# A change to a kernel

A Trainium2 kernel in raw Bass. Each change is traced through the code before it is run; then its result is given, and at the end why.

## The inputs

From the reference program:

~~~python
D_MODEL = 1024
BATCH = 1
SEQ = 512
DEPTH = 2
DEC_BATCH = 8
DEC_SEQ = 1
PAST_LEN = 4096
PAGE_SIZE = 128
ML_HEADS = 4
ML_DH = 128
ML_W = ML_HEADS * ML_DH
GLA_HEADS = 4
GLA_DK = 64
GLA_DV = 128
GLA_KW = GLA_HEADS * GLA_DK
GLA_VW = GLA_HEADS * GLA_DV
GLA_RANK = 16
GLA_TAU = 16.0
POOL_GROUPS = 4
POOL_GDIM = 128
POOL_W = POOL_GROUPS * POOL_GDIM
POOL_WINDOWS = (2, 4, 8, 16)
POOL_BUF = 15
N_BRANCH = 3
CHUNK = 64
D_FF = 2816
N_EXPERTS = 8
TOP_K = 2
D_FF_EXPERT = 1408
N_DENSE = (DEPTH + 1) // 2
N_MOE = DEPTH // 2
EPS = 1e-6
NEG = -1e30
IN_SPLITS = (ML_W, ML_W, ML_W, ML_HEADS, ML_HEADS, ML_W,
             GLA_KW, GLA_KW, GLA_VW, GLA_RANK, GLA_VW,
             POOL_W, N_BRANCH * D_MODEL)
D_IN = sum(IN_SPLITS)
kernel_name = 'hybrid_mlstm_gla_pool_decoder_step'
~~~

The reference program's inputs, by name, type and shape:

~~~text
x_prompt: float32 [1, 512, 1024]
x_sample: float32 [8, 1, 1024]
state_mlstm_C: float32 [2, 8, 4, 128, 128]
state_mlstm_n: float32 [2, 8, 4, 128]
state_mlstm_m: float32 [2, 8, 4]
state_gla_S: float32 [2, 8, 4, 64, 128]
state_pool_buf: float32 [2, 8, 15, 512]
norm1_g: float32 [2, 1024]
w_in: float32 [2, 1024, 7192]
mlstm_if_bias: float32 [2, 2, 4]
mlstm_norm_g: float32 [2, 512]
gla_gate_w: float32 [2, 16, 256]
gla_gate_b: float32 [2, 256]
gla_norm_g: float32 [2, 512]
pool_w: float32 [2, 4, 128, 128]
pool_scale: float32 [2, 512]
w_branch: float32 [2, 3, 512, 1024]
w_out: float32 [2, 1024, 1024]
norm2_g: float32 [2, 1024]
ffn_wg: float32 [1, 1024, 2816]
ffn_wu: float32 [1, 1024, 2816]
ffn_wd: float32 [1, 2816, 1024]
router_w: float32 [1, 1024, 8]
moe_wg: float32 [1, 8, 1024, 1408]
moe_wu: float32 [1, 8, 1024, 1408]
moe_wd: float32 [1, 8, 1408, 1024]
final_norm_g: float32 [1024]
~~~

## The kernel

This version passes the check below. Parts that the changes do not touch are left out, as marked.

~~~python
from contextlib import ExitStack
import numpy as np
import concourse.bass as bass
from concourse import mybir
F32 = mybir.dt.float32
F32R = mybir.dt.float32r
ALU = mybir.AluOpType
ACT = mybir.ActivationFunctionType
AX = mybir.AxisListType
P = 128
DEPTH = 2
D = 1024
KT = D // P
NP_TOK, NS_TOK = 512, 8
T = NP_TOK + NS_TOK
HALF = T // 2
TT = NP_TOK // P
H = 4
# ... lines 19 to 30 left out
ZEROS = SLOTS * D // P // 25
EPS = 1e-6
MASKED = -1e30
Z_SMALL, Z_GK, Z_GQ, Z_GV, Z_Q, Z_K, Z_V, Z_PU, Z_MO = 0, 1, 3, 5, 9, 13, 17, 21, 25
N_GATES = 2 * H + 3 * KT
N_QKVU = Z_MO - Z_Q
N_FILL = N_QKVU + N_GATES
S_BRANCH = Z_MO + N_GATES
S_OUT = S_BRANCH + KT // 2 * 3
S_MIX = S_OUT + KT
S_DOWN = 2 * F_TILES
S_FFN = S_DOWN + F_TILES
S_JOB = 3 * FE_TILES
LAYER1 = S_MIX + S_FFN
ROUTER = LAYER1 + S_MIX
MOE0 = ROUTER + 1
N_SLABS = MOE0 + E * S_JOB
O_BRANCH = Z_MO + N_GATES
O_OUT = O_BRANCH + KT // 2 * 6
O_MIX = O_OUT + KT
O_DOWN = 2 * F_TILES
O_FFN = O_DOWN + KT
O_LAYER1 = O_MIX + O_FFN
O_ROUTER = O_LAYER1 + O_MIX
RAW = 4
SPL = 3
FF_TILES = 6
FF_TURN = 2 * FF_TILES
# ... lines 59 to 64 stand in the diff
N_CONST = C_HM + 2
V_N1, V_N2, V_ML, V_GLA, V_GB, V_PS, V_FN, N_VEC = 0, 8, 16, 20, 24, 26, 30, 38
class Steps:
    def __init__(self, sem, **phases):
        self.sem, self.end, n = sem, {}, 0
# ... lines 70 to 73 left out
    def after(self, name, rep=0):
# ... lines 75 to 79 left out
    before = sum(place(m) == place(n) for m in range(n + 1))
# ... lines 81 to 92 left out
def branch_out(k):
    return O_BRANCH + k - 2 * H
def decoder(nc, slabs, x_in, vectors, if_bias, gate_w, pool_w, consts, ml_m0, ml_n0, ml_C0,
# ... lines 96 to 100 left out
    def sem(name):
        return ctx.enter_context(nc.semaphore(name))
    ps = ctx.enter_context(nc.psum_tensor("ps", [P, 8, 512], F32))
    slots = nc.dram_tensor("token_slots", (SLOTS, D), F32).ap()
# ... lines 105 to 127 left out
    br = sb("br", [P, 12, T], where=mix)
# ... lines 129 to 204 left out
    br_hi = sb("br_hi", [P, 12, T], F32R, where=late)
    br_lo = sb("br_lo", [P, 12, T], F32R, where=late)
    mixed = sb("mixed", [P, KT, T], where=late)
    gs = sb("gs", [P, GATE_PLACES, T], where=late)
    gt = sb("gt", [P, T], where=late)
# ... lines 210 to 224 left out
    second = sb("second", [P, 5, D], where=moe)
    first = sb("first", [P, 5, D], where=moe)
    rows_in = sb("rows_in", [P, D], where=moe)
    rest_in = sb("rest_in", [P, D // 4], where=moe)
    sb("beside_rest", [P, 3 * D // 4], where=moe)
    gain_row = sb("gain_row", [P, D], where=moe)
    xt = sb("xt", [P, 5, D], where=moe)
    yt = sb("yt", [P, 2, D], where=moe)
# ... lines 233 to 269 left out
    first_out_done = sem("first_out_done")
    emptied = [sem("emptied0"), sem("emptied1")]
# ... lines 272 to 283 left out
        sem(n) for n in ("st_S", "st_C", "st_nm", "st_Cs", "st_ns", "st_Ss", "st_pu", "st_y", "st_keep"))
# ... lines 285 to 288 left out
    rows = Steps(sem("rows"), gates=2, abs=2, exp=1, ln=1, logf=1, b=1, a=1, M=1, m=2, enm=1,
# ... lines 290 to 296 left out
    pool_phases = {"ext": 1}
    for gi in range(4):
        pool_phases[f"w{gi}"] = 3 * (gi + 1) + 5
        pool_phases[f"mm{gi}"] = 1
        pool_phases[f"y{gi}"] = 1
# ... lines 302 to 308 stand in the diff
    gate_in = [sem(f"gate_in{i}") for i in range(GATE_PLACES)]
    sig_ready, act_hi, act_lo = sem("sig_ready"), sem("act_hi"), sem("act_lo")
    rt = Steps(sem("routing"), logits=1, turn=1, lt=2, cmp=2, tie=1, rank=1, sum=1, picks=3, mask=1,
               counted=1, pass1=1, pass2=1, pass3=1, ends=1, first=1, base=1, slot=1, prod=1, sumslot=1,
               index=1, past=1, expert=1, tables=3)
# ... lines 314 to 333 left out
    def evac(o, j=0):
        return emptied[o % 2], j * FF_TILES + (o // 2 + 1)
# ... lines 336 to 339 left out
    def qkvu(i):
        return ((q, k, v)[i // H][:, i % H] if i < 3 * H else br[:, 8 + i - 3 * H])
    def gate_back(l, k):
        at = N_GATES * l + k
        return at % GATE_PLACES, (gate_in[at % GATE_PLACES], 16 * (at // GATE_PLACES + 1))
    def gate_kept(l, k):
        return gate_stored[k % 2], 16 * (N_GATES // 2 * l + k // 2 + 1)
    def split_whole(n, j=0):
        return lo_ready, rests(n, j)
    def out_ps(o):
        return ps[:, 2 * (o % 2):2 * (o % 2) + 2, 0:HALF]
# ... lines 351 to 364 left out
    def halves(ap):
        return ap.rearrange("p (a b) -> p a b", a=2)
# ... lines 367 to 371 left out
    def _(sp):
        sp.dma_start(vec[:], vectors).then_inc(vectors_in, 16)
        def load(n):
# ... lines 375 to 377 left out
            l, i = divmod(n - 6 - Z_MO, LAYER1)
            if 0 <= i < N_GATES:
                sp.wait_ge(*evac(l * O_LAYER1 + Z_MO + i))
                sp.dma_start(gates_kept[l, i], sq[:, i % 2]).then_inc(gate_stored[i % 2], 16)
        turns_from = S_MIX + 2 * FF_REST
        for i in range(2):
            half = slice(i * KT // 2, (i + 1) * KT // 2)
            sp.dma_start(x[:, half], x_in[:, half]).then_inc(x_in_half[i], 16)
# ... lines 386 to 416 left out
    def _(pool):
        steps = [0]
        def step(ins):
            ins.then_inc(po.sem, 1)
            steps[0] += 1
            pool.wait_ge(po.sem, steps[0])
        def pool_average(l, gi):
            w, tt_op = WINDOWS[gi], nc.gpsimd.tensor_tensor
            src, shift = br[:, 8 + gi, 0:NP_TOK], 1
            for level in range(gi + 1):
                to = pa[:, level % 2]
                step(tt_op(to[:, shift:], src[:, shift:], src[:, 0:NP_TOK - shift], ALU.add))
                step(nc.gpsimd.tensor_copy(to[:, 0:shift], src[:, 0:shift]))
                src, shift = to, 2 * shift
# ... lines 431 to 434 left out
            step(tt_op(pd[:, 0:NP_TOK], pd[:, 0:NP_TOK], br[:, 8 + gi, 0:NP_TOK], ALU.subtract))
            half = w // 2
            while half:
                step(tt_op(ext[:, gi, :, 16 - half:], ext[:, gi, :, 16 - half:],
                           ext[:, gi, :, 16 - 2 * half:16 - half], ALU.add))
                half //= 2
            step(nc.gpsimd.tensor_scalar(pred[:], ext[:, gi, :, 15], 1.0 / w, None, ALU.mult))
            step(tt_op(pd[:, NP_TOK:T], pred[:], br[:, 8 + gi, NP_TOK:T], ALU.subtract))
            steps[0] += 2
            pool.wait_ge(po.sem, po.after(f"y{gi}", l))
        for l in range(DEPTH):
            if l > 0:
                pool.wait_ge(*evac(O_LAYER1 - 1))
                pool.wait_ge(*evac(O_LAYER1 - 2))
# ... lines 449 to 465 left out
            for i in range(2):
                pool.wait_ge(*evac(l * O_LAYER1 + Z_MO - 1 - i))
            pool.dma_start(pool_u[l], br[:, 8:12, NP_TOK - POOL_BUF:T]).then_inc(st_pu, 16)
            pool.wait_ge(pool_loaded, 32 * (l + 1))
            steps[0] = po.total * l
            step(nc.gpsimd.tensor_copy(ext[:, :, :, POOL_BUF], br[:, 8:12, NP_TOK:T]))
# ... lines 472 to 490 left out
                    pool.dma_start(Cs[:, (h + 1) % 2], ml_C0[l, h + 1]).then_inc(C_in[(h + 1) % 2], 16)
                pool.wait_ge(ds.sem, ds.after("h", i))
                pool.dma_start(C_s[l, h], Cs[:, h % 2]).then_inc(st_Cs, 16)
            pool.dma_start(n_s[l], n_s0[:]).then_inc(st_ns, 16)
            pool.wait_ge(st_Cs, 16 * H * (l + 1))
# ... lines 496 to 511 stand in the diff
                        pool.wait_ge(gated, 2 * H * l + before + 1)
                    else:
                        pool.wait_ge(*evac(l * O_LAYER1 + branch_out(before)))
                pool.wait_ge(*gate_kept(l, k))
                at, back = gate_back(l, k)
                pool.dma_start(gs[:, at], gates_kept[l, k]).then_inc(back[0], 16)
            if l == 0:
                for k in range(N_GATES - 2, N_GATES):
                    pool.wait_ge(*evac(branch_out(k)))
# ... lines 521 to 526 left out
        def load_rows(first):
            pool.dma_start(rows_in[:], slots[bass.ds(first, P)]).then_inc(rows_loaded, 16)
            for b in range(4):
                pool.dma_start(rest_in[REST * b:REST * (b + 1)],
                               slots[bass.ds(first + P, REST), D // 4 * b:D // 4 * (b + 1)]).then_inc(
# ... lines 532 to 550 left out
        def rows_back(to, k, i, landed):
            rws = slice(0, tile_rows(i))
            pool.indirect_dma_start(to[rws, i], None, slots,
# ... lines 554 to 574 left out
    def _(act):
        def split_hi(n, j=0):
            act.wait_ge(arrived[place(n)], arrivals(n, j))
            if n >= SPL:
                act.wait_ge(slab_done, j * turn(n) + (n - SPL + 1))
            nc.scalar.activation(w_hi[:, n % SPL], raw[:, place(n)], ACT.Copy).then_inc(hi_ready, 1)
        def out_done(n):
            act.wait_ge(slab_done, n + 1)
# ... lines 583 to 591 left out
        def norm(r):
            act.wait_ge(ssq_ready, r + 1)
            nc.scalar.activation(halves(rs[:, 0]), ps[:, 4:6, 0:HALF], ACT.Ln, bias=eps,
                                 scale=1.0 / D).then_inc(rs_steps, 1)
            act.wait_ge(rs_steps, 2 * r + 1)
            nc.scalar.activation(rs[:, 0], rs[:, 0], ACT.Exp, scale=-0.5).then_inc(rs_steps, 1)
        def inputs(l, nb, ob):
            for i in range(Z_Q):
                n, o = nb + i, ob + i
                if i != 1:
                    split_hi(n + 2)
                if i == 0:
                    split_hi(n + 3)
# ... lines 605 to 611 left out
        def gla(l):
            act.wait_ge(g.sem, g.after("loga_pe", l))
            for j in range(2):
                nc.scalar.activation(halves(la[:, j]), ps[:, 4 + 2 * j:6 + 2 * j, 0:HALF], ACT.Identity,
                                     bias=vec[:, l, V_GB + j:V_GB + j + 1]).then_inc(g.sem, 1)
            fill(2)
            act.wait_ge(g.sem, g.after("abs", l))
            nc.scalar.activation(dec[:], dec[:], ACT.Exp, scale=-1.0).then_inc(g.sem, 1)
            act.wait_ge(rows.sem, rows.after("abs", l))
# ... lines 621 to 629 stand in the diff
            nc.scalar.activation(ge[:, 0], mid, ACT.Exp, scale=1.0 / 16).then_inc(g.sem, 1)
            nc.scalar.activation(ge[:, 1], end, ACT.Exp, scale=1.0 / 16).then_inc(g.sem, 1)
            nc.scalar.activation(ea[:], la[:, :, NP_TOK:T], ACT.Exp, scale=1.0 / 16).then_inc(g.sem, 1)
            act.wait_ge(g.sem, g.after("clip", l) + 3)
            nc.scalar.activation(dec[:, :, 0:NP_TOK], la[:, :, 0:NP_TOK], ACT.Exp,
# ... lines 635 to 647 left out
            for tt in range(TT):
# ... lines 649 to 651 left out
                nc.scalar.activation(br[:, 4:8, token_tile(tt)],
# ... lines 653 to 661 left out
        def mlstm(l):
            act.wait_ge(rows.sem, rows.after("sdiff", l))
            nc.scalar.activation(w3[:], w3[:], ACT.Exp).then_inc(rows.sem, 1)
            fill(4)
            for h in range(H):
                rep = H * l + h
                at = lambda name: act.wait_ge(ml.sem, ml.after(name, rep))
# ... lines 669 to 675 stand in the diff
                                         bias=acol[:, tt, h:h + 1]).then_inc(ml.sem, 1)
                for tt in range(TT - 1):
# ... lines 678 to 684 stand in the diff
                                     ACT.Copy).then_inc(ml.sem, 1)
                at("cst")
                nc.scalar.activation(den[:], ps[:, 7], ACT.Abs).then_inc(ml.sem, 1)
                fill(2)
                pool_out(l, h)
# ... lines 690 to 693 left out
        def pool_out(l, gi):
            act.wait_ge(po.sem, po.after(f"mm{gi}", l))
            act.wait_ge(st_pu, 16 * (l + 1))
            nc.scalar.activation(halves(br[:, 8 + gi]), ps[:, 4:6, 0:HALF], ACT.Copy,
                                 scale=vec[:, l, V_PS + gi:V_PS + gi + 1]).then_inc(po.sem, 1)
        def head_norm(l):
            act.wait_ge(ds.sem, ds.after("h", H * l + H - 1))
            for t in range(9):
                if t < 8:
                    i = 8 * l + t
                    if t >= 2:
                        act.wait_ge(hn_ssq, i - 1)
                    nc.scalar.activation(q[:, t % 2], br[:, t], ACT.Square).then_inc(hn_sq, 1)
# ... lines 707 to 711 left out
                if t > 0:
                    b, i = (t - 1) % 2, 8 * l + t - 1
                    act.wait_ge(hn_ssq, i + 1)
                    nc.scalar.activation(halves(mixed[:, t - 1]), ps[:, 4 + 2 * b:6 + 2 * b, 0:HALF],
                                         ACT.Ln, bias=eps, scale=1.0 / P).then_inc(hn_ln, 1)
            act.wait_ge(hn_ln, 8 * (l + 1))
# ... lines 718 to 723 stand in the diff
                fills[0] += 1
                if half or i >= N_FILL:
                    continue
                split_hi(fills[1] * LAYER1 + Z_Q + i + 2)
                if i > 0:
                    fill_out(fills[1], i - 1)
        def fill_out(l, i):
            n, o = l * LAYER1 + Z_Q + i, l * O_LAYER1 + Z_Q + i
# ... lines 732 to 734 left out
            out_done(n)
            if gate >= 2:
                act.wait_ge(*gate_kept(l, gate - 2))
            nc.scalar.activation(halves(sq[:, gate % 2]), out_ps(o), ACT.Copy).then_inc(emptied[o % 2], 1)
        def filled(l):
            fill(2 * N_FILL - fills[0])
            fill_out(l, N_FILL - 1)
        def gate_sigmoid(l, k):
            act.wait_ge(gate_scaled, N_GATES * l + k + 1)
            at = gate_back(l, k)[0]
            if H <= k < 2 * H:
                to = mixed[:, k - H]
            else:
                to = gs[:, at]
            nc.scalar.activation(to, gs[:, at], ACT.Sigmoid).then_inc(gate_sig, 1)
# ... lines 750 to 763 stand in the diff
                for kk in (2 * mp, 2 * mp + 1):
# ... lines 765 to 771 stand in the diff
                    if k < N_GATES:
                        gate_sigmoid(l, k)
            mixed_high(KT // 2 - 1)
            for m in range(KT):
                split_hi(nb + S_OUT + m + 2)
                if m < 2:
                    act.wait_ge(*gate_kept(l, N_GATES - 2 + m))
                gained_hi(2 * l + 1, m, evac(ob + O_OUT + m))
# ... lines 780 to 784 left out
        def hidden_tiles(nf, of, j, tiles):
            for t in range(tiles):
                split_hi(nf + 2 * t + 2, j)
                act.wait_ge(act_scaled, j * FF_TILES + (t + 1))
                nc.scalar.activation(sig[:], af[:, t % 2], ACT.Sigmoid).then_inc(sig_ready, 1)
                split_hi(nf + 2 * t + 3, j)
                act.wait_ge(*evac(of + 2 * t + 1, j))
                nc.scalar.activation(hidden(a_hi, j, t), af[:, t % 2], ACT.Copy).then_inc(act_hi, 1)
        def feed_forward(nf, of):
# ... lines 794 to 798 left out
            for s in range(F_TILES):
                split_hi(nf + S_DOWN + s + 2)
                while m < KT and (F_TILES * (m + 1) - 1) // 8 == s:
                    gained_hi(2, m, evac(of + O_DOWN + m))
# ... lines 803 to 809 left out
        def turned(i, to, of, ready):
            rws = tile_rows(i)
            act.wait_ge(of, i + 1)
            nc.scalar.activation(to[0:rws, i].rearrange("p (a d) -> p a d", a=2),
                                 ps[0:rws, pair(i):pair(i) + 2], ACT.Copy).then_inc(ready, 1)
        def routing():
            split_hi(ROUTER + 2)
            split_hi(MOE0 + 2)
# ... lines 818 to 820 left out
            for rws, tiles in own_rows:
                nc.scalar.activation(rs_col[rws, tiles], ps[rws, 3, tiles], ACT.Ln,
                                     bias=eps[rws], scale=1.0 / D).then_inc(rs_col_steps, 1)
# ... lines 824 to 831 left out
        def expert_pass(j):
            s0, f0 = MOE0, j * FE_TILES
            last = FE_TILES - 1
            for f in range(FE_TILES):
                if f > 1:
                    split_hi(s0 + gate_slab(f) + 2, j)
                elif f == 0:
                    nc.scalar.activation(msig[0:1, 0:1], eps[0:1], ACT.Sigmoid).then_inc(table_loaded, 1)
                    split_hi(s0 + gate_slab(f) + 3, j)
# ... lines 841 to 844 left out
                if f > 1:
                    split_hi(s0 + gate_slab(f) + 3, j)
                if f == 0:
                    split_hi(s0 + down_slab(0), j)
                elif f < last:
                    split_hi(s0 + down_slab(f - 1) + 2, j)
                act.wait_ge(m_act, f0 + (f + 1))
                nc.scalar.activation(ma_parts[:, f % 2, 0:CAP], ma[:, f % 2], ACT.Copy).then_inc(m_hi, 1)
                if f == 0:
                    split_hi(s0 + down_slab(0) + 1, j)
            split_hi(s0 + down_slab(last - 1) + 2, j)
            gathered_hi(j + 1, 1)
            gathered_hi(j + 1, 0)
            split_hi(s0 + down_slab(last) + 2, j)
            split_hi(s0 + 2, j + 1)
# ... lines 860 to 864 left out
        def last_norm():
            for i in range(6):
                if i < 5:
# ... lines 868 to 872 left out
                    nc.scalar.activation(rst[rws, i:i + 1], ssq[rws, i:i + 1], ACT.Sqrt, bias=eps[rws],
                                         scale=1.0 / D).then_inc(fin_root, 1)
# ... lines 875 to 879 left out
        fills = [0, 0]
        act.wait_ge(vectors_in, 16)
        split_hi(0)
        for kk in range(KT):
            gained_hi(0, kk, (x_in_half[kk // 4], 16))
        split_hi(1)
# ... lines 886 to 888 left out
        for l in range(DEPTH):
            nb, ob = l * LAYER1, l * O_LAYER1
            inputs(l, nb, ob)
            fills[:] = 0, l
            gla(l)
# ... lines 894 to 900 stand in the diff
            else:
                routing()
                act.wait_ge(rt.sem, rt.after("tables"))
                passes_act = act.value_load(jt[:, NJ:NJ + 1], min_val=E, max_val=PASSES)
                gathered_hi(0, 1)
# ... lines 906 to 911 left out
    def _(dve):
        tt_op = nc.vector.tensor_tensor
        ts_op = nc.vector.tensor_scalar
        stt_op = nc.vector.scalar_tensor_tensor
        def split_lo(n, j=0):
            dve.wait_ge(hi_ready, j * turn(n) + (n + 1))
            tt_op(w_lo[:, n % SPL], raw[:, place(n)], w_hi[:, n % SPL].bitcast(F32),
                  ALU.subtract).then_inc(lo_ready, 1)
        def out_done(n):
            dve.wait_ge(slab_done, n + 1)
        def gained_lo(r, kk):
            dve.wait_ge(h_hi_ready, 8 * r + kk + 1)
            stt_op(h_lo[:, kk], x[:, kk], gain_of(r)[:, kk:kk + 1], h_hi[:, kk].bitcast(F32), ALU.mult,
                   ALU.subtract).then_inc(h_lo_ready, 1)
# ... lines 926 to 933 left out
        def inputs(l, nb, ob):
            for i in range(Z_Q):
                n, o = nb + i, ob + i
                if i != 1:
                    split_lo(n + 2)
                out_done(n)
                if i == Z_SMALL:
                    for first, buf in ((0, row_i), (32, row_f)):
                        nc.vector.tensor_copy(halves(buf[:]), out_ps(o)[first:first + H]).then_inc(small_copied, 1)
                    nc.vector.tensor_copy(halves(glr[:]), out_ps(o)[64:80]).then_inc(emptied[o % 2], 1)
                    split_lo(nb + 3)
                    dve.wait_ge(rs_steps, 4 * l + 2)
                    dve.wait_ge(small_copied, 2 * (l + 1))
                    dve.wait_ge(*evac(o))
                    for n_rows, buf in ((H, row_i), (H, row_f), (16, glr)):
                        tt_op(buf[:], buf[:], rs[0:n_rows, 0], ALU.mult).then_inc(small_scaled, 1)
                for first, last, buf, at, scale in ((Z_GK, Z_GQ, gk, 0, None), (Z_GQ, Z_GV, gq, 0, DK ** -0.5),
                                                    (Z_GV, Z_Q, gv, 0, None)):
                    if first <= i < last:
                        to = halves(buf[:, at + i - first])
                        if scale is None:
                            ins = tt_op(to, out_ps(o), halves(rs[:, 0]), ALU.mult)
                        else:
                            ins = stt_op(to, out_ps(o), scale, halves(rs[:, 0]), ALU.mult, ALU.mult)
                        ins.then_inc(emptied[o % 2], 1)
        def gla(l):
            at = lambda name, more=0: dve.wait_ge(g.sem, g.after(name, l) + more)
            inc = lambda ins: ins.then_inc(g.sem, 1)
            at("y")
            inc(stt_op(dec[:], la[:], -1.0, la[:], ALU.mult, ALU.max))
            inc(ts_op(la[:], la[:], 0.0, None, ALU.min))
            rows_gates(l)
# ... lines 966 to 977 stand in the diff
                    c = tt * P + P // 2 - 1
                    inc(ts_op(la[:, j, token_tile(tt)], dec[:, j, token_tile(tt)], dec[:, j, c:c + 1],
                              -1280.0, ALU.subtract, ALU.max))
            at("diff")
            inc(ts_op(la[:, :, 0:NP_TOK], la[:, :, 0:NP_TOK], 1280.0, None, ALU.min))
# ... lines 983 to 994 left out
            for tt in range(TT):
# ... lines 996 to 1005 left out
                for j in range(2):
                    for half in range(2):
                        rws = slice(64 * half, 64 * half + 64)
                        c = 256 * j + P * half
# ... lines 1010 to 1016 left out
        def gla_decode(l):
            for j in range(2):
# ... lines 1019 to 1025 left out
                for half in range(2):
                    spread(inc, gdiag[:, half], gt8[:, 1 + half])
# ... lines 1028 to 1036 left out
                inc(nc.vector.tensor_copy(br[:, 4 + 2 * j:6 + 2 * j, NP_TOK:T],
                                          ps[:, 6, 0:16].rearrange("p (b h) -> p h b", h=2)))
        def spread(inc, to, rows8):
            inc(tt_op(to, rows8.unsqueeze(1).to_broadcast([NS_TOK, NS_TOK, P]),
# ... lines 1041 to 1047 left out
        def rows_gates(l):
            at, inc = rows_at(l), rows_inc
            at("gates")
            inc(stt_op(row_M[:], row_f[:], -1.0, row_f[:], ALU.mult, ALU.max))
            inc(ts_op(row_f[:], row_f[:], 0.0, None, ALU.min))
        def rows_sums(l):
            at, inc = rows_at(l), rows_inc
            at("ln")
            inc(tt_op(row_f[:], row_f[:], row_M[:], ALU.subtract))
# ... lines 1057 to 1059 left out
        def rows_maxima(l):
            at, inc = rows_at(l), rows_inc
            at("b")
            inc(tt_op(row_i[:, pr], row_i[:, pr], row_b[:, pr], ALU.subtract))
# ... lines 1064 to 1072 left out
        def rows_samples(l):
# ... lines 1074 to 1080 left out
            inc(tt_op(w3[:, 0], row_i[:, sa], m_new[:], ALU.subtract))
            inc(tt_op(w3[:, 1], m_inter[:], m_new[:], ALU.subtract))
# ... lines 1083 to 1091 left out
        def mlstm(l):
            for h in range(H):
                rep = H * l + h
                at = lambda name: dve.wait_ge(ml.sem, ml.after(name, rep))
                inc = lambda ins: ins.then_inc(ml.sem, 1)
                at("turn")
                inc(nc.vector.tensor_copy(vt[:], ps[:, 5].rearrange("p (a d) -> p a d", d=P)))
# ... lines 1099 to 1107 stand in the diff
                              ALU.mult))
                fill(1)
                at("sc23")
                for tt in range(2, 4):
                    at_ps = ps[:, 4, 256 * (tt - 2):256 * (tt - 2) + NP_TOK - tt * P]
# ... lines 1113 to 1122 left out
                inc(tt_op(br[:, h, 0:NP_TOK], ps[:, 6], den2[:], ALU.mult))
                fill(3)
                at("h")
        def mlstm_decode(l):
# ... lines 1127 to 1129 left out
            for i in range(2):
                dve.wait_ge(*evac(l * O_LAYER1 + Z_PU - 1 - i))
            for h in range(H):
# ... lines 1133 to 1174 left out
                inc(tt_op(br[:, h, NP_TOK:T], num8[:], ps[:, 4, 0:NS_TOK], ALU.mult))
                fill(1)
        def fill(k):
            for _ in range(k):
                i, half = divmod(fills[0], 2)
                fills[0] += 1
                if half or i >= N_FILL:
                    continue
                split_lo(fills[1] * LAYER1 + Z_Q + i + 2)
                if 1 <= i < 1 + N_QKVU:
                    qkvu_out(fills[1], i - 1)
        def qkvu_out(l, i):
            o = l * O_LAYER1 + Z_Q + i
            out_done(l * LAYER1 + Z_Q + i)
            to, root = halves(qkvu(i)), halves(rs[:, 0])
            if H <= i < 2 * H:
                ins = stt_op(to, out_ps(o), P ** -0.5, root, ALU.mult, ALU.mult)
            else:
                ins = tt_op(to, out_ps(o), root, ALU.mult)
            ins.then_inc(emptied[o % 2], 1)
        def gate_scale(l, k):
            if k >= N_GATES:
                return
            at, back = gate_back(l, k)
            dve.wait_ge(*back)
            tt_op(gs[:, at], gs[:, at], rs[:, 0], ALU.mult).then_inc(gate_scaled, 1)
        def gates(l):
            for s, n in mixers_done(l):
# ... lines 1203 to 1208 stand in the diff
                gain = vec[:, l, V_ML + k:V_ML + k + 1]
                stt_op(br[:, k], br[:, k], gain, mixed[:, k], ALU.mult, ALU.mult).then_inc(hn_n, 1)
                at = gate_back(l, k)[0]
                dve.wait_ge(hn_n, 3 * H * l + k + max(0, k - H) + 1)
                if k >= H:
                    tt_op(br[:, k], br[:, k], gs[:, at], ALU.mult).then_inc(hn_n, 1)
                    dve.wait_ge(hn_n, 3 * H * l + 2 * k - H + 2)
# ... lines 1216 to 1254 stand in the diff
            for m in range(KT):
                n, o = nb + S_OUT + m, ob + O_OUT + m
                split_lo(n + 2)
                out_done(n)
                tt_op(halves(x[:, m]), halves(x[:, m]), out_ps(o), ALU.add).then_inc(emptied[o % 2], 1)
# ... lines 1260 to 1269 left out
        def mixed_low(l, mp):
            for kk in (2 * mp, 2 * mp + 1):
                dve.wait_ge(mixed_hi_ready, 8 * l + kk + 1)
                tt_op(mixed_lo[:, kk], mixed[:, kk], mixed_hi[:, kk].bitcast(F32),
                      ALU.subtract).then_inc(mixed_lo_ready, 1)
        def hidden_tiles(nf, of, j, tiles):
            for t in range(tiles):
                o, f = of + 2 * t, j * FF_TILES + (t + 1)
                split_lo(nf + 2 * t + 2, j)
                dve.wait_ge(slab_done, j * FF_TURN + (nf + 2 * t + 1))
                tt_op(halves(af[:, t % 2]), out_ps(o), halves(rs[:, 0]), ALU.mult).then_inc(act_scaled, 1)
                dve.wait_ge(act_scaled, f)
                tt_op(rs[:, 1], af[:, t % 2], rs[:, 0], ALU.mult).then_inc(emptied[o % 2], 1)
                split_lo(nf + 2 * t + 3, j)
                dve.wait_ge(*evac(o, j))
# ... lines 1285 to 1288 left out
                tt_op(halves(af[:, t % 2]), halves(rs[:, 1]), out_ps(o + 1), ALU.mult).then_inc(
                    emptied[(o + 1) % 2], 1)
                dve.wait_ge(act_hi, f)
                tt_op(hidden(a_lo, j, t), af[:, t % 2], hidden(a_hi, j, t).bitcast(F32),
                      ALU.subtract).then_inc(act_lo, 1)
                dve.wait_ge(act_lo, f)
        def feed_forward(nf, of):
# ... lines 1296 to 1300 left out
            for s in range(F_TILES):
                split_lo(nf + S_DOWN + s + 2)
                while m < KT and (F_TILES * (m + 1) - 1) // 8 == s:
                    o = of + O_DOWN + m
                    out_done(nf + S_DOWN + s)
                    tt_op(halves(x[:, m]), halves(x[:, m]), out_ps(o), ALU.add).then_inc(
                        emptied[o % 2], 1)
# ... lines 1308 to 1313 left out
        def gathered_lo(p, b):
            dve.wait_ge(hg_hi_ready, p * 3 + (2 if b else 3))
            tt_op(hg_part(b, 1), gathered_ps(b), hg_part(b, 0).bitcast(F32),
                  ALU.subtract).then_inc(hg_lo_ready, 1)
            if b:
                tt_op(hg_rest(1), gathered_rest(), hg_rest(0).bitcast(F32),
                      ALU.subtract).then_inc(hg_lo_ready, 1)
        def routing():
            split_lo(ROUTER + 2)
# ... lines 1323 to 1325 left out
            out_done(ROUTER)
            inc(nc.vector.tensor_copy(halves(lrow[:]), out_ps(O_ROUTER)[0:E]))
# ... lines 1328 to 1364 left out
            inc(tt_op(slot_base[:], ends[:], passes[:], ALU.subtract))
# ... lines 1366 to 1392 left out
        def shares():
# ... lines 1394 to 1400 left out
            inc(tt_op(comb[:], lt[:], wide, ALU.subtract))
# ... lines 1402 to 1431 left out
        def expert_pass(j):
            s0, f0 = MOE0, j * FE_TILES
            last = FE_TILES - 1
            for f in range(FE_TILES):
                if f > 1:
                    split_lo(s0 + gate_slab(f) + 2, j)
# ... lines 1438 to 1440 left out
                if f == 0:
                    split_lo(s0 + 2, j)
                    split_lo(s0 + gate_slab(f) + 3, j)
                dve.wait_ge(m_sig, f0 + (f + 1))
                tt_op(ma[:, f % 2], gsum[:], msig[:], ALU.mult).then_inc(m_gate, 1)
                if f == 1:
                    split_lo(s0 + down_slab(0) + 2, j)
                elif 1 < f < last:
                    split_lo(s0 + gate_slab(f) + 3, j)
# ... lines 1450 to 1453 left out
                if f == last:
                    split_lo(s0 + gate_slab(f) + 3, j)
                elif f == 0:
                    split_lo(s0 + down_slab(0), j)
                elif f > 1:
                    split_lo(s0 + down_slab(f - 1) + 2, j)
                lo_of_act(f, f0)
                if f == 0:
                    add_rest(j + 1)
                    split_lo(s0 + down_slab(0) + 1, j)
            split_lo(s0 + down_slab(last - 1) + 2, j)
            gathered_lo(j + 1, 1)
            gathered_lo(j + 1, 0)
            split_lo(s0 + down_slab(last) + 2, j)
# ... lines 1468 to 1474 left out
        def lo_of_act(f, f0):
            dve.wait_ge(m_hi, f0 + (f + 1))
            for cols, lo_at in ((slice(0, P), CAP + REST), (slice(P, CAP), CAP)):
                tt_op(ma_parts[:, f % 2, lo_at:lo_at + cols.stop - cols.start], ma[:, f % 2, cols],
                      ma_parts[:, f % 2, cols].bitcast(F32), ALU.subtract).then_inc(m_lo, 1)
# ... lines 1480 to 1506 left out
        fills = [0, 0]
        dve.wait_ge(vectors_in, 16)
        split_lo(0)
        for kk in range(KT):
            gained_lo(0, kk)
        split_lo(1)
# ... lines 1513 to 1515 left out
        for l in range(DEPTH):
            nb, ob = l * LAYER1, l * O_LAYER1
            inputs(l, nb, ob)
            fills[:] = 0, l
# ... lines 1520 to 1525 left out
            gates(l)
            merge(l, nb, ob)
# ... lines 1528 to 1542 left out
    def _(pe):
# ... lines 1544 to 1554 left out
        def out_free(o, j=0):
            if o >= 2:
                pe.wait_ge(*evac(o - 2, j))
        def slab_to_out(n, o, in_hi, in_lo, ready=None, j=0, squares_at=None):
            slab_ready(n, j)
            out_free(o, j)
            for kk in range(KT):
                if ready is not None:
                    pe.wait_ge(ready[0], 8 * ready[1] + kk + 1)
                ins = tile_product(out_ps(o), n % SPL, kk, in_hi, in_lo, kk, kk == 0, kk == KT - 1)
# ... lines 1565 to 1578 left out
        def gla(l, ob):
# ... lines 1580 to 1587 left out
            pe.wait_ge(*evac(ob + Z_Q - 1))
            pe.wait_ge(*evac(ob + Z_Q - 2))
# ... lines 1590 to 1623 left out
        def gla_decode(l):
            pe.wait_ge(gc.sem, gc.after("ns", TT * l + TT - 1))
            for j in range(2):
# ... lines 1627 to 1636 left out
                for half in range(2):
                    for c in range(2):
                        ins = exact(ps[64 * half:64 * half + 64, 4 + c],
                                    gt8[:, 0, 64 * half:64 * half + 64],
                                    gdiag[:, half, 4 * c:4 * c + 4])
                ins.then_inc(gla_outer_done, 1)
                fill(2)
                pe.wait_ge(dg.sem, dg.after("add", rep))
# ... lines 1645 to 1647 left out
        def mlstm(l):
# ... lines 1649 to 1662 left out
            for i in range(2):
                pe.wait_ge(*evac(l * O_LAYER1 + Z_PU - 1 - i))
# ... lines 1665 to 1727 left out
        def head_norm(l):
            pe.wait_ge(po.sem, po.after("y3", l))
            for t in range(8):
# ... lines 1731 to 1737 left out
                ins.then_inc(hn_ssq, 1)
                if t % 2:
                    fill(1)
        def fill(k):
            for _ in range(k):
                i, half = divmod(fills[0], 2)
                fills[0] += 1
                if i >= N_FILL:
                    continue
                n, o = fills[1] * LAYER1 + Z_Q + i, fills[1] * O_LAYER1 + Z_Q + i
                if not half:
                    slab_ready(n)
                    out_free(o)
                for kk in range(4 * half, 4 * half + 4):
                    ins = tile_product(out_ps(o), n % SPL, kk, h_hi, h_lo, kk, kk == 0, kk == KT - 1)
                if half:
# ... lines 1754 to 1765 stand in the diff
                                               4 * branch + kk, kk == 0, kk == 3)
                        ins.then_inc((first_out_done, slab_done)[i], 1)
            for m in range(KT):
                slab_to_out(nb + S_OUT + m, ob + O_OUT + m, mixed_hi, mixed_lo,
                            None if m else (mixed_lo_ready, l))
# ... lines 1771 to 1775 left out
        def feed_forward(nf, of):
# ... lines 1777 to 1784 left out
            for s in range(F_TILES):
                n = nf + S_DOWN + s
                slab_ready(n)
                for tile in range(8):
# ... lines 1789 to 1794 left out
                    ins = tile_product(out_ps(o), n % SPL, tile, a_hi, a_lo, f, f == 0, f == F_TILES - 1)
# ... lines 1796 to 1838 left out
        def expert_pass(j):
# ... lines 1840 to 1852 left out
            def down(f):
# ... lines 1854 to 1857 left out
                for a, (at, w) in enumerate(((0, w_hi), (0, w_lo), (CAP + REST, w_hi))):
# ... lines 1859 to 1863 left out
                for a, w in enumerate((w_hi, w_lo)):
# ... lines 1865 to 1884 left out
        fills = [0, 0]
        for l in range(DEPTH):
            nb, ob = l * LAYER1, l * O_LAYER1
            for i in range(Z_Q):
                slab_to_out(nb + i, ob + i, h_hi, h_lo, None if i else (h_lo_ready, 2 * l))
# ... lines 1890 to 1892 left out
            fills[:] = 0, l
            gla(l, ob)
# ... lines 1895 to 1898 left out
            fill(2 * N_FILL - fills[0])
            merge(l, nb, ob)
# ... lines 1901 to 1924 left out
def _columns(w, groups):
    return [w[:, c:c + P].reshape(-1, P, P).transpose(1, 0, 2) for c in groups]
def _slabs(a):
    out = []
    widths = (512, 512, 512, 4, 4, 512, 256, 256, 512, 16, 512, 512, 3072)
    mq, mk, mv, mi, mf, mo, gq, gk, gv, glr, go, pu, gates = np.cumsum((0,) + widths[:-1]).tolist()
    for l in range(DEPTH):
        w = a["w_in"][l]
        small = np.zeros((D, P), w.dtype)
        small[:, 0:4], small[:, 32:36], small[:, 64:80] = (
            w[:, mi:mi + 4], w[:, mf:mf + 4], w[:, glr:glr + 16])
        out += _columns(small, (0,))
# ... lines 1937 to 1950 stand in the diff
            for f in range(F_TILES):
                out += [gate[f], up[f]]
            down = _tiles(a["ffn_wd"][0]).transpose(0, 2, 1, 3).reshape(-1, 8, P, P)
            out += list(down.transpose(0, 2, 1, 3))
        else:
            router = np.zeros((D, P), w.dtype)
            router[:, 0:E] = a["router_w"][0]
            out += _columns(router, (0,))
            for e in range(E):
# ... lines 1960 to 1963 left out
                out.append(down[FE_TILES - 1])
    assert len(out) == N_SLABS
    return np.stack(out)
def _constants():
    con = np.zeros((P, N_CONST), np.float32)
    con[:, C_ID:C_ID + P] = np.eye(P)
    con[:, C_ONE:C_ONE + P] = 1
    causal = np.arange(P)[:, None] <= np.arange(P)[None, :]
    con[:, C_NEG:C_NEG + P] = np.where(causal, 0, MASKED)
# ... lines 1973 to 1975 left out
    for gi, w in enumerate(WINDOWS):
        con[:, C_INV + 16 * gi:C_INV + 16 * gi + 16] = 1 / np.minimum(np.arange(16) + 1, w)
    con[:, C_IOTA:C_IOTA + WIDE] = np.arange(WIDE)
    con[:, C_PART:C_PART + 2 * NJ] = (np.arange(P)[:, None, None] + CAP * np.arange(NJ)[:, None] +
                                      P * np.arange(2)).reshape(P, 2 * NJ)
    con[:, C_TIE:C_TIE + 64] = (np.arange(8)[None, :] < np.arange(8)[:, None]).reshape(1, 64)
# ... lines 1982 to 1986 left out
def kernel(**inputs):
    import concourse.bacc as bacc
    from concourse.bass_utils import run_bass_kernel_spmd
    a = {name: np.asarray(value) for name, value in inputs.items()}
    tokens = np.concatenate((a["x_prompt"].reshape(NP_TOK, D), a["x_sample"].reshape(NS_TOK, D)))
    vectors = np.stack([np.concatenate([_vector(a[n][l]) for n in (
# ... lines 1993 to 2009 left out
    outs = {
# ... lines 2011 to 2017 left out
    for name in arrays:
        arrays[name] = np.ascontiguousarray(arrays[name])
        args.append(nc.dram_tensor(name, arrays[name].shape, F32, kind="ExternalInput").ap())
    for name, shape in outs.items():
        args.append(nc.dram_tensor(name, shape, F32, kind="ExternalOutput").ap())
    args.append(nc.dram_tensor("gates_kept", (DEPTH, N_GATES, P, T), F32).ap())
    decoder(nc, *args)
    got = run_bass_kernel_spmd(nc, [arrays], core_ids=[0]).results[0]
    y = got["y_out"].transpose(2, 1, 0).reshape(T, D)
    u = got["pool_u"].transpose(0, 3, 2, 1).reshape(DEPTH, POOL_BUF + NS_TOK, 512)
    return (
        y[:NP_TOK].reshape(1, NP_TOK, D), y[NP_TOK:].reshape(NS_TOK, 1, D),
# ... lines 2030 to 2034 left out
        u[:, None, :POOL_BUF], np.concatenate((got["pool_keep"], u[:, POOL_BUF:][:, :, None]), 2),
    )
~~~

## The check

Each version is built for the chip and then run in the instruction-level simulator with its race detector on. The run must end, and the outputs must be finite and agree with the reference within bounds. A version can fail by a data race, a semaphore race, a deadlock, NaN or inf, wrong values, a read of memory that it has not written, or a refusal by the build. The simulator fills memory that was never written with NaN and refuses most reads of bytes that still belong to an earlier tile.

## Change 1, to the kernel above

~~~diff
--- before.py
+++ after.py
@@ -59,6 +59,7 @@
 FF_TURNS, FF_REST = divmod(F_TILES, FF_TILES)
 GATE_PLACES = 6
 AHEAD = 4
+LAST_FILL = 5
 C_ID, C_ONE, C_NEG, C_KEEP, C_SEL, C_INV, C_IOTA = 0, 128, 256, 384, 512, 1024, 1088
 C_PART = C_IOTA + WIDE
 C_TIE, C_EPS, C_HM = C_PART + 2 * NJ, C_PART + 2 * NJ + 64, C_PART + 2 * NJ + 65
@@ -302,7 +303,6 @@
     po = Steps(sem("pool"), **pool_phases)
     hn_n, hn_sq, hn_ssq = sem("head_normed"), sem("head_squared"), sem("head_ssq")
     hn_ln, hn_rs = sem("head_ln"), sem("head_rs")
-    br_lo_gpsimd = sem("br_lo_gpsimd")
     gated, br_hi_ready, br_lo_ready = sem("gated"), sem("br_hi_ready"), sem("br_lo_ready")
     gate_sig, mix_steps = sem("gate_sig"), sem("mix_steps")
     gate_stored = [sem("gate_stored0"), sem("gate_stored1")]
@@ -496,16 +496,7 @@
             pool.wait_ge(st_ns, 16 * (l + 1))
             for s, n in mixers_done(l):
                 pool.wait_ge(s, n)
-            def branch_rest(t, nth):
-                pool.wait_ge(br_hi_ready, 12 * l + nth)
-                nc.gpsimd.tensor_tensor(br_lo[:, t], br[:, t], br_hi[:, t].bitcast(F32),
-                                        ALU.subtract).then_inc(br_lo_gpsimd, 1)
             for k in range(N_GATES):
-                if k == GATE_PLACES:
-                    for t in range(8, 12):
-                        branch_rest(t, t - 7)
-                if k in (10, 11, 12, 13):
-                    branch_rest(k - 6, k - 1)
                 if k >= GATE_PLACES:
                     before = k - GATE_PLACES
                     if before < 2 * H:
@@ -621,9 +612,10 @@
             nc.scalar.activation(row_M[:], row_M[:], ACT.Exp, scale=-1.0).then_inc(rows.sem, 1)
             act.wait_ge(g.sem, g.after("exp", l))
             nc.scalar.activation(dec[:], dec[:], ACT.Ln, bias=1.0).then_inc(g.sem, 1)
+            fill(2)
             act.wait_ge(rows.sem, rows.after("exp", l))
             nc.scalar.activation(row_M[:], row_M[:], ACT.Ln, bias=1.0).then_inc(rows.sem, 1)
-            fill(4)
+            fill(2)
             act.wait_ge(g.sem, g.after("clip", l))
             mid = dec[:, :, P // 2 - 1:NP_TOK:P]
             end = la[:, :, P - 1:NP_TOK:P]
@@ -669,7 +661,6 @@
                 at("turn")
                 nc.scalar.activation(kt[:], ps[:, 4].rearrange("p (a d) -> p a d", d=P),
                                      ACT.Copy).then_inc(ml.sem, 1)
-                fill(2)
                 at("dm")
                 for tt in range(TT):
                     nc.scalar.activation(wgt[:, tt, token_tile(tt)], dm[:, tt], ACT.Exp,
@@ -678,7 +669,7 @@
                     rest = slice((tt + 1) * P, NP_TOK)
                     nc.scalar.activation(wgt[:, tt, rest], ps[:, 6, rest], ACT.Exp,
                                          bias=acol[:, tt, h:h + 1]).then_inc(ml.sem, 1)
-                fill(2)
+                fill(4)
                 at("out")
                 nc.scalar.activation(C_t[:, h], ps[:, 5, 0:P], ACT.Copy).then_inc(ml.sem, 1)
                 nc.scalar.activation(n_row[:, h * P:(h + 1) * P], ps[0:1, 5, P:2 * P],
@@ -718,6 +709,8 @@
             for t in range(0, 8, 2):
                 nc.scalar.activation(mixed[:, t:t + 2], mixed[:, t:t + 2], ACT.Exp,
                                      scale=-0.5).then_inc(hn_rs, 1)
+                if t == 2:
+                    fill(2)
         def fill(k):
             for _ in range(k):
                 i, half = divmod(fills[0], 2)
@@ -750,14 +743,15 @@
         def gates(l):
             for k in range(AHEAD):
                 gate_sigmoid(l, k)
-            fill(2)
-            for j in (8, 9, 10, 11, 0, 1, 2, 3, 4, 5, 6, 7):
-                if j < 8:
-                    act.wait_ge(gated, 8 * l + j + 1)
+            for j in range(2 * H):
+                if j < LAST_FILL:
+                    fill(2)
+                elif j == LAST_FILL:
+                    filled(l)
+                    split_hi(l * LAYER1 + S_BRANCH + 2)
+                act.wait_ge(gated, 8 * l + j + 1)
                 nc.scalar.activation(br_hi[:, j], br[:, j], ACT.Copy).then_inc(br_hi_ready, 1)
-                if j < 8:
-                    gate_sigmoid(l, j + AHEAD)
-                    fill(2)
+                gate_sigmoid(l, j + AHEAD)
         def merge(l, nb, ob):
             def mixed_high(mp):
                 act.wait_ge(mix_steps, 16 * l + 4 * (mp + 1))
@@ -765,7 +759,8 @@
                     nc.scalar.activation(mixed_hi[:, kk], mixed[:, kk], ACT.Copy).then_inc(
                         mixed_hi_ready, 1)
             for s in range(KT // 2 * 3):
-                split_hi(nb + S_BRANCH + s + 2)
+                if s > 0:
+                    split_hi(nb + S_BRANCH + s + 2)
                 if s in (4, 7, 10):
                     mixed_high(s // 3 - 1)
                 for k in (2 * H + AHEAD + 2 * s, 2 * H + AHEAD + 2 * s + 1):
@@ -894,7 +889,6 @@
             mlstm(l)
             head_norm(l)
             gates(l)
-            filled(l)
             merge(l, nb, ob)
             if l == 0:
                 feed_forward(S_MIX, O_MIX)
@@ -966,12 +960,12 @@
             fill(2)
             at("ln")
             inc(tt_op(la[:], la[:], dec[:], ALU.subtract))
+            fill(2)
             at("loga")
             for j in range(2):
                 for tt in range(TT):
                     inc(nc.vector.tensor_tensor_scan(dec[:, j, token_tile(tt)], la[:, j, token_tile(tt)],
                                                      la[:, j, token_tile(tt)], 0.0, ALU.add, ALU.bypass))
-            fill(2)
             at("scan")
             for j in range(2):
                 for tt in range(TT):
@@ -1099,9 +1093,9 @@
                 at("copies")
                 inc(tt_op(dm[:], ps[:, 6].rearrange("p (a d) -> p a d", d=P),
                           neg_mask.unsqueeze(1).to_broadcast([P, TT, P]), ALU.add))
-                fill(2)
                 at("exps")
                 inc(nc.vector.tensor_copy(wcol[:], wgt[:, :, NP_TOK - 1]))
+                fill(2)
                 at("sc01")
                 for tt in range(2):
                     inc(tt_op(wgt[:, tt, tt * P:], wgt[:, tt, tt * P:], ps[:, 4 + tt, 0:NP_TOK - tt * P],
@@ -1203,6 +1197,11 @@
                 dve.wait_ge(s, n)
             for k in range(AHEAD):
                 gate_scale(l, k)
+            dve.wait_ge(hn_ssq, 8 * (l + 1))
+            for t in range(2 * H, 3 * H):
+                nc.vector.tensor_copy(br_hi[:, t], br[:, t]).then_inc(br_hi_ready, 1)
+            for t in range(2 * H, 3 * H):
+                branch_lo(l, t)
             fill(2)
             for k in range(2 * H):
                 dve.wait_ge(hn_rs, 4 * l + k // 2 + 1)
@@ -1216,39 +1215,52 @@
                 dve.wait_ge(gate_sig, N_GATES * l + k + 1)
                 tt_op(br[:, k], br[:, k], mixed[:, k - H] if k >= H else gs[:, at], ALU.mult).then_inc(gated, 1)
                 gate_scale(l, k + AHEAD)
-                if 0 < k <= H:
-                    dve.wait_ge(br_hi_ready, 12 * l + 4 + k)
-                    tt_op(br_lo[:, k - 1], br[:, k - 1], br_hi[:, k - 1].bitcast(F32),
-                          ALU.subtract).then_inc(br_lo_ready, 1)
-                fill(2)
-            fill(2 * N_FILL - fills[0])
+                if k > 0:
+                    branch_lo(l, k - 1)
+                if k < LAST_FILL:
+                    fill(2)
+                elif k == LAST_FILL:
+                    fill(2 * N_FILL - fills[0])
+                    split_lo(l * LAYER1 + S_BRANCH + 2)
+                elif k == LAST_FILL + 1:
+                    branch_outs(l, 0, 0)
+            for i in range(2):
+                gate_scale(l, 2 * H + AHEAD + i)
+            branch_lo(l, 2 * H - 1)
+        def branch_lo(l, t):
+            dve.wait_ge(br_hi_ready, 12 * l + (t + H) % (3 * H) + 1)
+            tt_op(br_lo[:, t], br[:, t], br_hi[:, t].bitcast(F32), ALU.subtract).then_inc(br_lo_ready, 1)
+        def branch_outs(l, mp, s):
+            n, ob = l * LAYER1 + S_BRANCH + 3 * mp + s, l * O_LAYER1
+            for i in range(2):
+                if i == 0:
+                    dve.wait_ge(first_out_done, 12 * l + 3 * mp + s + 1)
+                else:
+                    out_done(n)
+                k = 2 * H + 6 * mp + 2 * s + i
+                o = ob + branch_out(k)
+                at = gate_back(l, k)[0]
+                dve.wait_ge(gate_sig, N_GATES * l + k + 1)
+                steps = 16 * l + 4 * mp + 2 * (s - 1) + i
+                if s > 0 and steps > 0:
+                    dve.wait_ge(mix_steps, steps)
+                to = gt[:] if s else mixed[:, 2 * mp + i]
+                tt_op(halves(to), out_ps(o), halves(gs[:, at]), ALU.mult).then_inc(
+                    emptied[o % 2], 1)
+                if s > 0:
+                    dve.wait_ge(*evac(o))
+                    dve.wait_ge(*evac(ob + branch_out(2 * H + 6 * mp + i)))
+                    tt_op(mixed[:, 2 * mp + i], mixed[:, 2 * mp + i], gt[:], ALU.add).then_inc(
+                        mix_steps, 1)
+                if mp + s > 0:
+                    gate_scale(l, k + AHEAD)
         def merge(l, nb, ob):
-            steps = 16 * l
             for mp in range(KT // 2):
-                for s, outs in enumerate((((0, 0), (1, 0)), ((0, 1), (1, 1)), ((2, 0), (2, 1)))):
+                for s in range(3):
                     n = nb + S_BRANCH + 3 * mp + s
-                    split_lo(n + 2)
-                    for i, (branch, m) in enumerate(outs):
-                        if i == 0:
-                            dve.wait_ge(first_out_done, 12 * l + 3 * mp + s + 1)
-                        else:
-                            out_done(n)
-                        k = 2 * H + 6 * mp + 2 * s + i
-                        o = ob + branch_out(k)
-                        at = gate_back(l, k)[0]
-                        dve.wait_ge(gate_sig, N_GATES * l + k + 1)
-                        if branch > 0 and steps > 0:
-                            dve.wait_ge(mix_steps, steps)
-                        to = mixed[:, 2 * mp + m] if branch == 0 else gt[:]
-                        tt_op(halves(to), out_ps(o), halves(gs[:, at]), ALU.mult).then_inc(
-                            emptied[o % 2], 1)
-                        if branch > 0:
-                            dve.wait_ge(*evac(o))
-                            dve.wait_ge(*evac(ob + branch_out(2 * H + 6 * mp + 2 * m)))
-                            tt_op(mixed[:, 2 * mp + m], mixed[:, 2 * mp + m], gt[:], ALU.add).then_inc(
-                                mix_steps, 1)
-                            steps += 1
-                        gate_scale(l, k + AHEAD)
+                    if n > nb + S_BRANCH:
+                        split_lo(n + 2)
+                        branch_outs(l, mp, s)
                     if mp > 0 and s == 1:
                         mixed_low(l, mp - 1)
             mixed_low(l, KT // 2 - 1)
@@ -1754,12 +1766,12 @@
                     ins.then_inc(slab_done, 1)
         def merge(l, nb, ob):
             for mp in range(KT // 2):
-                for s, outs in enumerate(((0, 1), (0, 1), (2, 2))):
+                for s, branch in enumerate((2, 0, 1)):
                     n, o = nb + S_BRANCH + 3 * mp + s, ob + O_BRANCH + 6 * mp + 2 * s
                     slab_ready(n)
-                    for i, branch in enumerate(outs):
-                        if mp == 0 and s == 0:
-                            pe.wait_ge(*((br_lo_ready, H * (l + 1)), (br_lo_gpsimd, 2 * H * (l + 1)))[branch])
+                    if mp == 0:
+                        pe.wait_ge(br_lo_ready, 12 * l + 4 * (s + 1))
+                    for i in range(2):
                         out_free(o + i)
                         for kk in range(4):
                             ins = tile_product(out_ps(o + i), n % SPL, 4 * i + kk, br_hi, br_lo,
@@ -1937,14 +1949,11 @@
         for start, tiles in ((gk, 2), (gq, 2), (gv, 4), (mq, 4), (mk, 4), (mv, 4), (pu, 4), (mo, 4), (go, 4)):
             out += _columns(w, range(start, start + tiles * P, P))
         for m in range(0, D, 2 * P):
-            out += _columns(w, (gates + c + D * n for n, c in (
-                (0, m), (1, m), (0, m + P), (1, m + P), (2, m), (2, m + P))))
+            out += _columns(w, (gates + c + D * n for n in (2, 0, 1) for c in (m, m + P)))
         wb = a["w_branch"][l]
         for m in range(0, D, 2 * P):
-            half = {(n, c): _columns(wb[n], (c,))[0] for n in range(3) for c in (m, m + P)}
-            for c in (m, m + P):
-                out.append(np.concatenate((half[0, c], half[1, c]), 1))
-            out.append(np.concatenate((half[2, m], half[2, m + P]), 1))
+            for n in (2, 0, 1):
+                out.append(np.concatenate([_columns(wb[n], (c,))[0] for c in (m, m + P)], 1))
         out += list(_tiles(a["w_out"][l]))
         if l == 0:
             up, gate = _tiles(a["ffn_wu"][0]), _tiles(a["ffn_wg"][0])
~~~

### Trace

1. Hunks in order.
   - `LAST_FILL = 5` is added.
   - Semaphore `br_lo_gpsimd` is removed.
   - Pool loses `branch_rest` (writes to `br_lo[4:12]`, waits on `br_hi_ready`).
   - ACT `gla`: one `fill(4)` becomes two `fill(2)`, one of them earlier. ACT `mlstm`: the `fill(2)` after "turn" joins the later one. ACT `head_norm`: a new `fill(2)` at t == 2.
   - ACT `gates`: `br_hi` 8..11 is dropped; `filled` and the split of slab S_BRANCH+2 move inside. ACT `merge` skips its first split, and the outer `filled(l)` goes.
   - DVE `gla` and `mlstm`: a `fill(2)` moves in each.
   - DVE `gates`: copies to `br_hi` 8..11, all `br_lo`, the rest of the fills, and the first branch outputs. `merge` uses `branch_outs`.
   - PE branch order is (2, 0, 1), with waits on `br_lo_ready`.
   - The host order of gate columns and branch slabs changes.

2. Host against device order. Gate columns run (2,m),(2,m+P),(0,m),(0,m+P),(1,m),(1,m+P), and the device uses `k = 2 * H + 6 * mp + 2 * s + i`. So s = 0,1,2 is branch 2,0,1 and i is the column. Each branch slab holds columns m and m+P of one branch, four tiles each. PE reads weight tile `4 * i + kk` and activation tile `4 * branch + kk`. Each output pair goes to `mixed[2mp+i]`, directly for s = 0 and through `gt` after. All agree; three branches still sum.

3. Does `br_hi_ready` mix increments? DVE adds 4 for t = 8..11, then `branch_lo` waits `12l + (t+4)%12 + 1`, which is 1,2,3,4. Only then can DVE issue the first `gated`. ACT adds its j-th after `gated >= 8l+j+1`, giving 5..12; `branch_lo(0)` waits 5 and `branch_lo(7)` waits 12. In layer 1 DVE starts from a waited 12. The two engines' increments are therefore ordered.

4. PE reads. `br_lo_ready` rises only on DVE: 1..4 for tiles 8..11, 5..8 for 0..3, 9..12 for 4..7. PE waits 4, 8, 12 at s = 0,1,2 for branches 2,0,1, and for layer 1 16, 20, 24. Each `br_lo` write follows a wait for its `br_hi`, so both operands are covered.

5. May DVE write `br_hi[8:12]` so early? `late` memory overlays mixer buffers. DVE first passes `mixers_done(l)`, and `gate_scale(0..3)` waits for `gate_in`, whose DMAs Pool issues after its `st_Cs` and `st_ns` waits. Then `hn_ssq >= 8(l+1)` says PE has read every square in `q`, and PE had waited "y3", the ACT write of `br[8+gi]`. Sources and overlays are ordered. `br_lo` is already an F32R output of a DVE operation, so an F32R destination on DVE is not new.

6. Does that `hn_ssq` wait block DVE while PE's `fill(1)` in `head_norm` needs a low split? PE runs 4 half fills there. With D DVE slab fills done before `gates`, slabs up to D+1 are split. PE's count on entry, and any fills in lines 1520 to 1525, are left out; equal counts reach only D+1. The printed lines show no failure.

7. ACT `fill(2)` at t == 2. ACT's visible slab fills after that point are 1 + 5 before `filled`; DVE's are 1 + 5 before its remainder. In the old code both had 1 + 8, so the indices still match. ACT's fill A needs slab A-1 done, and its low split came from DVE fill A-3, already past. PE has left `head_norm`, because ACT waited `hn_ln`. DVE's own fill A waits for the high split just made.

8. The loop, first trips. DVE k = 0 needs `gate_sig(0)` from ACT's prologue, then issues `gated`, scale 4, and fill A+1. ACT j = 0 does fill A+1, then waits `gated`. At k = 1 `branch_lo(0)` needs ACT j = 0, available.

9. Trip 5. ACT enters `filled` before `gated` 6. DVE k = 5 needs `gate_sig(5)`, issued at j = 1; scale 9, whose Pool load needs `gated` 4; and `branch_lo(4)`, from j = 4. It reaches its own `fill(2 * N_FILL - fills[0])`, and the two engines run together with PE. The fill at i = 47 splits slab 58. Then slab 59 is split by both; its slot needs `slab_done` 57, that is slab 56, the last gate. No cycle.

10. Trip 6. `branch_outs(l,0,0)` needs slab 57: its splits came from fill i = 46, and output places from ACT's evacuation of gates 30 and 31. It needs `gate_sig(9)`, given at ACT j = 5 after scale 9. ACT's j = 6 needs `gated` 7 and scale 10, both issued earlier in the trip. This also closes.

11. Is `mixed[0]` or `mixed[1]` still live then? They held the sigmoids of gates 4 and 5, read at k = 4 and 5. `branch_lo(5)` waited for ACT's j = 5, which waited `gated` 6, so both reads are finished. Trips 6 and 7 use `mixed[2]` and `mixed[3]`, rewritten only in mp = 1, after `branch_lo(7)`.

12. Gate pipeline. Scales run 0..11 in the loop, 12 and 13 after it, then `branch_outs` for k = 10 scales 14. The first pair scales none. Pool loads 12 and 13 after `gated` 7 and 8, and 14 after the evacuation of branch output k = 8, slot 14 % 6 = 2. ACT takes 12 and 13 at merge s = 0. Counts stay in order.

13. `mix_steps`: 16l + 4mp + 2(s-1) + i equals the additions already issued, for example 2 at mp = 0, s = 2, i = 0. It covers `gt` reuse and the previous sum. `mixed_high(0)` at s = 4 needs 4. The split skipped at s = 0 in `merge` is the one for slab 59 done in `gates`; no slab is doubled.

14. Moved fills in `gla` and `mlstm`. DVE's earlier fill follows "ln", which ACT signals just before its own moved fill. In `mlstm`, DVE fills after "exps", and ACT's `fill(4)` comes directly after those. PE's fills in lines 1580 to 1727 are left out, so its slack against the later high split cannot be counted. `slab_done` and `evac` waits still guard data, so only a hang would be possible there.

15. Weighing. The riskiest new access is DVE's early write of `br_hi[8:12]` over mixer memory, closed by `dve.wait_ge(hn_ssq, 8 * (l + 1))` with the `mixers_done` and `gate_in` waits. No fault follows from the printed lines; the residual risk is a cycle through unseen PE fills. The forecast is a pass.

Verdict before the run: it passes the check (chance of passing: 80 in 100).

### Result

The version passed the check.

## Why change 1 passed

A near version deadlocked:

~~~text
DeadlockException: Deadlock detected!
simulate(): machine quiescent with 12 timeline(s) still parked — deadlock:
  Core 0: DVE waits for PL, PL waits for DVE.
  The program has branches, so an instruction said to be still to come may never run.
  Core 0: DVE is stuck at I-4449 (TensorTensor, kernel.py:1194): gate_in1 (Sem170) is 32 and must be >= 48. PL I-1264 (DMACopy, kernel.py:508) would add 16, but comes 1 instruction after I-1263, where PL is stuck; 8 more instructions would add to it.
[cut]
~~~

From that version to this one:

~~~diff
--- before.py
+++ after.py
@@ -1225,4 +1225,6 @@
                 elif k == LAST_FILL + 1:
                     branch_outs(l, 0, 0)
+            for i in range(2):
+                gate_scale(l, 2 * H + AHEAD + i)
             branch_lo(l, 2 * H - 1)
         def branch_lo(l, t):
@@ -1251,5 +1253,6 @@
                     tt_op(mixed[:, 2 * mp + i], mixed[:, 2 * mp + i], gt[:], ALU.add).then_inc(
                         mix_steps, 1)
-                gate_scale(l, k + AHEAD)
+                if mp + s > 0:
+                    gate_scale(l, k + AHEAD)
         def merge(l, nb, ob):
             for mp in range(KT // 2):
~~~

The easiest place to break is the gate pipeline around the early `branch_outs(l, 0, 0)`, which DVE runs in trip k = LAST_FILL + 1 = 6, before trip 7 has issued its `gated`. With AHEAD = 4, outputs k = 8 and 9 would scale gates 12 and 13.

The code fixes what gate 13 needs. Its place is 13 % 6 = 1 and its count is 16 * (13 // 6 + 1) = 48. The Pool loads it with before = 13 - 6 = 7, so it first waits for `gated` to reach 8 in layer 0. DVE issues that eighth increment only in trip 7.

The near version called `gate_scale(l, k + AHEAD)` without a condition. Its message fits exactly: DVE is stuck with `gate_in1` at 32, needing 48, while PL is stuck one instruction before DMACopy I-1264. The message says that PL waits for DVE but does not print the semaphore. Of Pool's two waits before that load, `gate_kept` counts SP's stores and `gated` counts DVE's increments, so it is `gated` at 8.

In this version `if mp + s > 0:` keeps the first pair from scaling. The loop `gate_scale(l, 2 * H + AHEAD + i)` after trip 7 scales 12 and 13, when `gated` 8 has been issued. That also keeps the scales in index order, which `gate_sigmoid` counts on through `gate_scaled`; in the near version 12 and 13 would come before 11. The deciding rule, that a wait must not precede the same queue's increment it depends on, comes from the code and is confirmed by the message.

On a chip. No chip run of this version is shown, and a pass in the simulator leaves that open.

The trace in hindsight. The forecast was right. Step 12 decided it: "The first pair scales none", with loads 12 and 13 placed after `gated` 7 and 8 and their scales after the loop. It did not spell out that scaling 13 in trip 6 would close a cycle.

Step 12 has one false count, "Scales run 0..11 in the loop". Scales 0 to 3 come from `for k in range(AHEAD)` before it, and the loop scales 4 to 11. The conclusion stands.

Step 7 is false where it says "PE has left `head_norm`, because ACT waited `hn_ln`". PE's last `fill(1)` there comes after its last `hn_ssq` increment, so PE may still be in that half fill when ACT passes the wait.

Steps 6 and 14 rested on left-out lines, the PE fills and DVE's work before `gates`. The pass settles for the simulator that the moved fills, the `hn_ssq` wait and the early `br_hi` writes cause no hang or race there.

To carry over. When a stage of a look-ahead pipeline is moved into an earlier loop trip, work out which increment its prefetch needs through the other queue, and check that this engine issues that increment before the wait.
